# A change to a kernel

A Trainium2 kernel in Tile. Each change is traced through the code before it is run; then its result is given, and at the end why.

## The inputs

From the reference program:

~~~python
D_MODEL = 2048
BATCH = 1
SEQ = 256
DEPTH = 1
N_META = 16
ATTN_HEADS = 8
ATTN_HEAD_DIM = 128
D_ATTN = ATTN_HEADS * ATTN_HEAD_DIM
D_SSM = D_MODEL // 2
SSM_GROUP = 16
SSM_GROUPS = D_SSM // SSM_GROUP
SSM_STATE = 64
D_FF = 5632
CONV_WIDTH = 3
Q_BLOCK = 128
EPS = 1e-6
IN_SPLITS = [D_ATTN, D_ATTN, D_ATTN, ATTN_HEADS, D_SSM, D_MODEL, D_MODEL]
N_IN = sum(IN_SPLITS)
IN_OFFSETS = [int(o) for o in np.cumsum(IN_SPLITS)[:-1]]
kernel_name = "hybrid_s5_forgetting_attn_convffn"
_drawn_inputs = setup_inputs
def setup_inputs(seed: int = 0) -> dict:
    key = jax.random.key(seed)
    ks = jax.random.split(key, 24)
    nrm = lambda k, s, sc: jax.random.normal(k, s, jnp.float32) * sc
    Dp = DEPTH
    n_idx = jnp.arange(SSM_STATE, dtype=jnp.float32)
    return {
        "x": nrm(ks[0], (BATCH, SEQ, D_MODEL), 1.0),
        "meta": nrm(ks[1], (N_META, D_MODEL), 1.0),
        "g_mix": 1.0 + nrm(ks[2], (Dp, D_MODEL), 0.01),
        "w_in": nrm(ks[3], (Dp, D_MODEL, N_IN), D_MODEL ** -0.5),
        "b_f": jax.random.uniform(ks[4], (Dp, ATTN_HEADS), jnp.float32, 1.0, 6.0),
        "lam_re": -0.5 + nrm(ks[5], (Dp, SSM_GROUPS, SSM_STATE), 0.01),
        "lam_im": math.pi * n_idx + nrm(ks[6], (Dp, SSM_GROUPS, SSM_STATE), 0.01),
        "log_dt": jax.random.uniform(ks[7], (Dp, SSM_GROUPS), jnp.float32, math.log(1e-3), math.log(1e-1)),
        "b_re": nrm(ks[8], (Dp, SSM_GROUPS, SSM_STATE, SSM_GROUP), (2 * SSM_GROUP) ** -0.5),
        "b_im": nrm(ks[9], (Dp, SSM_GROUPS, SSM_STATE, SSM_GROUP), (2 * SSM_GROUP) ** -0.5),
        "c_re": nrm(ks[10], (Dp, SSM_GROUPS, SSM_GROUP, SSM_STATE), (2 * SSM_STATE) ** -0.5),
        "c_im": nrm(ks[11], (Dp, SSM_GROUPS, SSM_GROUP, SSM_STATE), (2 * SSM_STATE) ** -0.5),
        "d_skip": nrm(ks[12], (Dp, D_SSM), 1.0),
        "w_glu": nrm(ks[13], (Dp, D_SSM, 2 * D_MODEL), D_SSM ** -0.5),
        "w_attn_o": nrm(ks[14], (Dp, D_ATTN, D_MODEL), D_ATTN ** -0.5),
        "w_out": nrm(ks[15], (Dp, D_MODEL, D_MODEL), D_MODEL ** -0.5),
        "g_ffn": 1.0 + nrm(ks[16], (Dp, D_MODEL), 0.01),
        "w_up": nrm(ks[17], (Dp, D_MODEL, 2 * D_FF), D_MODEL ** -0.5),
        "conv_w": nrm(ks[18], (Dp, CONV_WIDTH, D_FF), CONV_WIDTH ** -0.5),
        "conv_b": nrm(ks[19], (Dp, D_FF), 0.01),
        "w_down": nrm(ks[20], (Dp, D_FF, D_MODEL), D_FF ** -0.5),
        "g_final": 1.0 + nrm(ks[21], (D_MODEL,), 0.01),
    }
def setup_inputs(seed=0):
    import zlib
    import numpy as np
    out = dict(_drawn_inputs(seed))
    spreads = {}
    factors = {'g_mix': 8.0,
     'lam_re': 64.0,
     'lam_im': 38.68,
     'log_dt': 38.832,
     'b_re': 54.008,
     'b_im': 53.864,
     'c_re': 54.44,
     'c_im': 54.864,
     'g_ffn': 32.797,
     'conv_b': 45.794,
     'g_final': 30.56}
    for name, (base, spread) in spreads.items():
        noise = np.random.default_rng([zlib.crc32(name.encode()), seed]).standard_normal(out[name].shape)
        drawn = base * np.exp(spread * noise) if base else spread * noise
        out[name] = __import__('jax').numpy.asarray(drawn.astype(out[name].dtype))
    for name, factor in factors.items():
        out[name] = (out[name] * factor).astype(out[name].dtype)
    return out
~~~

## The kernel

This version passes the check below. Parts that the changes do not touch are left out, as marked.

~~~python
import math
from collections import deque
import numpy as np
import concourse.bass as bass
import concourse.tile as tile
from concourse import mybir
F32 = mybir.dt.float32
F32R = mybir.dt.float32r
I32 = mybir.dt.int32
AF = mybir.ActivationFunctionType
ALU = mybir.AluOpType
PSUM = bass.MemoryType.PSUM
DRAM = bass.MemoryType.DRAM
P = 128
D = 2048
KT = D // P
L = 272
T0 = 14
NT = L - T0
NO = 256
H = 8
QB = 86
QN = 3
S_T = 32
NJ = L // 2
J0 = T0 // 2
NY = NJ - J0
DFF = 5632
FT = DFF // P
EPS = 1e-6
UNIT = 1024
C_GMIX, C_GFFN, C_CW, C_CB, C_DSK, C_LR, C_LI, C_LDT, C_BF, N_PRM = 0, 16, 32, 164, 208, 216, 248, 280, 312, 313
K_ID, K_M16, K_GL, K_SEL, K_ONE, N_CST = 0, 128, 256, 258, 266, 394
U_B = 16
U_GB = U_B + 48
U_AO = U_GB + 32
U_GA = U_AO + 16
U_GLU = U_GA + 32
U_OUT = U_GLU + 32
U_UP = U_OUT + 32
U_DN = U_UP + 4 * FT
N_UNITS = U_DN + 2 * FT
def hybrid_block(tc, hT, wall, wf, prm, cst, bc, gfin, out):
    nc = tc.nc
    V, A, G, PE = nc.vector, nc.scalar, nc.gpsimd, nc.tensor
    pools = {}
    def open_pool(key, **kw):
        cm = tc.tile_pool(name=key, **kw)
        pools[key] = (cm, cm.__enter__())
        return pools[key][1]
    def close_pool(key):
        pools.pop(key)[0].__exit__(None, None, None)
    sched = tc.manual_schedule()
    sched.__enter__()
    const = open_pool("const", bufs=1)
    dram = open_pool("dram", bufs=1, space=DRAM)
    wpool = open_pool("wpool", bufs=1)
    apool = open_pool("apool", bufs=1, side="right")
    LOAD_AHEAD, CAST_AHEAD = 6, 2
# ... lines 60 to 63 left out
    st = {}
    def dv(n=1):
        for _ in range(n):
            if dvq:
                popped[0] += 1
                dvq.popleft()()
    def load(i, parts=1):
        if i >= N_UNITS or i in raws:
            return
        raws[i] = wpool.tile([P, UNIT], F32, tag="raw", name=f"raw{i}", bufs=4)
        n = UNIT // parts
        for c in range(parts):
            nc.sync.dma_start(raws[i][:, c * n:(c + 1) * n], wall[i][:, c * n:(c + 1) * n])
    def cast(i, parts=1):
        if i >= N_UNITS:
            return
        w = raws.pop(i)
        hi = wpool.tile([P, UNIT], F32R, tag="hi", name=f"hi{i}", bufs=3)
        lo = wpool.tile([P, UNIT], F32R, tag="lo", name=f"lo{i}", bufs=3)
        if parts == 1:
            A.copy(hi, w)
        cuts = [0, 344, 688, UNIT] if dvq else [0, UNIT]
        if parts > 1:
            cuts = list(range(0, UNIT + 1, UNIT // parts))
        for a, b in zip(cuts, cuts[1:]):
            if parts > 1:
                A.copy(hi[:, a:b], w[:, a:b])
            V.tensor_sub(lo[:, a:b], w[:, a:b], hi[:, a:b].bitcast(F32))
            dv()
        his[i], los[i] = hi, lo
    csb = const.tile([P, N_CST], F32, name="csb")
    psb = const.tile([P, N_PRM], F32, name="psb")
    ident = csb[:, K_ID:K_ID + P]
    glm = csb[:, K_GL:K_GL + 2]
    ones = csb[:, K_ONE:K_ONE + P]
    hgH = apool.tile([P, KT, L], F32R, name="hgH")
    hgL = apool.tile([P, KT, L], F32R, name="hgL")
    rstd = const.tile([P, L], F32, name="rstd")
    ssq = const.tile([P, L], F32, name="ssq")
    def newton_rsqrt(dst, src, pool, n, tag, emit=lambda f: f()):
        p = dst.shape[0]
        x, nh, t = (pool.tile([p, n], F32, name=tag + c) for c in "xht")
        bi = pool.tile([p, n], I32, name=tag + "i")
        emit(lambda: V.tensor_scalar(x, src, 1.0 / D, EPS, ALU.mult, ALU.add))
        emit(lambda: V.tensor_single_scalar(bi, x.bitcast(I32), 1, ALU.logical_shift_right))
        emit(lambda: V.tensor_scalar(nh, x, -0.5, None, ALU.mult))
        emit(lambda: V.tensor_scalar(dst.bitcast(I32), bi, -1.0, 1597463007.0, ALU.mult, ALU.add))
        for _ in range(3):
            emit(lambda: V.tensor_mul(t, dst, dst))
            emit(lambda: V.tensor_mul(t, t, nh))
            emit(lambda: V.scalar_tensor_tensor(dst, t, 1.5, dst, ALU.add, ALU.mult))
    mix = open_pool("mix", bufs=1)
    agH = mix.tile([P, H, NT], F32R, name="agH")
    agL = mix.tile([P, H, NT], F32R, name="agL")
    gb = mix.tile([P, KT, NT], F32, name="gb")
    fq = mix.tile([QB, QN, H], F32, name="fq")
    nF_d = dram.tile([H, L], F32, name="nF_d")
    ssm = open_pool("ssm", bufs=1)
    u = ssm.tile([P, 8, 2, NJ], F32, name="u")
    acoef = ssm.tile([P, 4, S_T], F32, name="acoef")
    Bc = ssm.tile([P, 2, S_T, 2, 16], F32, name="Bc")
    Cc = ssm.tile([P, 2, S_T, 2, 16], F32, name="Cc")
    K0 = ssm.tile([P, 8, P], F32, name="K0")
# ... lines 127 to 129 left out
    h = pro.tile([P, KT, L], F32, name="h")
    wfs = pro.tile([P, KT, 32], F32, name="wfs")
    bcs = pro.tile([P, 4, S_T, 16], F32, name="bcs")
    cp = open_pool("coef", bufs=1, side="right")
    nc.scalar.dma_start(psb, prm)
    nc.sync.dma_start(h[:, 0:1, :], hT[:, 0:1, :])
    load(0, 4)
    nc.sync.dma_start(h[:, 1:2, :], hT[:, 1:2, :])
    load(1)
    nc.sync.dma_start(h[:, 2:5, :], hT[:, 2:5, :])
    load(2)
    nc.sync.dma_start(h[:, 5:10, :], hT[:, 5:10, :])
    load(3)
    nc.sync.dma_start(h[:, 10:16, :], hT[:, 10:16, :])
    def hg_prep(kt):
        if kt >= KT:
            return
        g = psb[:, C_GMIX + kt:C_GMIX + kt + 1]
        A.activation(hgH[:, kt, :], h[:, kt, :], AF.Copy, scale=g)
        V.scalar_tensor_tensor(hgL[:, kt, :], h[:, kt, :], g, hgH[:, kt, :].bitcast(F32),
                               ALU.mult, ALU.subtract)
        sq = pro.tile([P, L], F32, tag="sq", name=f"sq{kt}", bufs=2)
        A.activation(sq if kt else ssq, h[:, kt, :], AF.Square)
        if kt:
            V.tensor_add(ssq, ssq, sq)
    class Coef:
        def __init__(self, pool, p, n, tag):
            self.pool, self.p, self.n, self.tag, self.k, self.spare = pool, p, n, tag, 0, []
        def new(self):
            if self.spare:
                return self.spare.pop()
            self.k += 1
            return self.pool.tile([self.p, self.n], F32, name=f"{self.tag}{self.k}")
        def free(self, *ts):
            self.spare.extend(ts)
        def ts(self, x, s1, o1, s2=None, o2=None, dst=None):
            r = self.new() if dst is None else dst
            if s2 is None:
                dvq.append(lambda: V.tensor_scalar(r, x, s1, None, o1))
            else:
                dvq.append(lambda: V.tensor_scalar(r, x, s1, s2, o1, o2))
            return r
        def tt(self, x, y, op, dst=None):
            r = self.new() if dst is None else dst
            dvq.append(lambda: V.tensor_tensor(r, x, y, op))
            return r
        def stt(self, x, s, o1, y, o2, dst=None):
            r = self.new() if dst is None else dst
            dvq.append(lambda: V.scalar_tensor_tensor(r, x, s, y, o1, o2))
            return r
        def recip(self, x):
            dvq.append(lambda: V.reciprocal(x, x))
        def horner(self, x, cs):
            q = self.ts(x, cs[0], ALU.mult)
            for c in cs[1:]:
                self.stt(q, c, ALU.add, x, ALU.mult, dst=q)
            return q
        def exp_parts(self, x):
            magic = 12582912.0 + 127.0
            x = self.ts(x, -87.0, ALU.max, 88.0, ALU.min)
            t = self.ts(x, 1.4426950408889634, ALU.mult, magic, ALU.add)
            k = self.ts(t, -magic, ALU.add)
            r = self.stt(k, -0.693359375, ALU.mult, x, ALU.add, dst=x)
            self.stt(k, 2.12194440e-4, ALU.mult, r, ALU.add, dst=r)
            self.free(k)
            em1 = self.horner(r, [1.0 / math.factorial(n) for n in range(8, 0, -1)])
            self.free(r)
            dvq.append(lambda: V.tensor_single_scalar(t.bitcast(I32), t.bitcast(I32), 23, ALU.logical_shift_left))
            return t, em1
        def exp(self, x):
            pw, em1 = self.exp_parts(x)
            self.free(pw)
            return self.stt(em1, 1.0, ALU.add, pw, ALU.mult, dst=em1)
    def queue_coefs():
# ... lines 204 to 207 left out
        c.tt(rd, l2, ALU.add, dst=rd)
# ... lines 209 to 218 left out
        s2 = c.tt(phi, phi, ALU.mult, dst=t)
# ... lines 220 to 227 left out
        c.tt(nr, mm1, ALU.add, dst=nr)
        aim = c.stt(cs_sn, 2.0, ALU.mult, mag, ALU.mult, dst=cs_sn)
        are = c.ts(nr, 1.0, ALU.add, dst=mm1)
        a2r, a2i = acoef[:, 0, :], acoef[:, 3, :]
        w = c.tt(aim, aim, ALU.mult, dst=mag)
        c.tt(are, are, ALU.mult, dst=a2r)
        c.tt(a2r, w, ALU.subtract, dst=a2r)
        c.ts(a2r, 1.0, ALU.mult, dst=acoef[:, 1, :])
        c.stt(are, 2.0, ALU.mult, aim, ALU.mult, dst=a2i)
        c.ts(a2i, -1.0, ALU.mult, dst=acoef[:, 2, :])
        zr = c.tt(nr, lr, ALU.mult)
        c.tt(aim, li, ALU.mult, dst=w)
        c.tt(zr, w, ALU.add, dst=zr)
        c.tt(zr, rd, ALU.mult, dst=zr)
        zi = c.tt(aim, lr, ALU.mult)
        c.tt(nr, li, ALU.mult, dst=w)
        c.tt(zi, w, ALU.subtract, dst=zi)
        c.tt(zi, rd, ALU.mult, dst=zi)
        c.tt(zr, are, ALU.mult, dst=rd)
        c.tt(zi, aim, ALU.mult, dst=w)
        ar = c.tt(rd, w, ALU.subtract, dst=rd)
        c.tt(zr, aim, ALU.mult, dst=w)
        ai = c.tt(zi, are, ALU.mult)
        c.tt(ai, w, ALU.add, dst=ai)
        def cmul(e, tag, dre, dim, xr, xi, yr, yi, conj):
            ca = cp.tile([P, S_T, 16], F32, name="ca" + tag)
            cb = cp.tile([P, S_T, 16], F32, name="cb" + tag)
            q = dvq.append if e is V else (lambda f: f())
            xr, xi = (x.unsqueeze(2).broadcast_to([P, S_T, 16]) for x in (xr, xi))
            q(lambda: e.tensor_tensor(ca, yr, xr, ALU.mult))
            q(lambda: e.tensor_tensor(cb, yi, xi, ALU.mult))
            q(lambda: e.tensor_tensor(dre, ca, cb, ALU.add if conj else ALU.subtract))
            q(lambda: e.tensor_tensor(ca, yi, xr, ALU.mult))
            q(lambda: e.tensor_tensor(cb, yr, xi, ALU.mult))
            q(lambda: e.tensor_tensor(dim, ca, cb, ALU.subtract if conj else ALU.add))
        G.tensor_copy(Cc[:, 0, :, 1, :], bcs[:, 2])
        G.tensor_scalar(Cc[:, 1, :, 1, :], bcs[:, 3], -1.0, None, ALU.mult)
        dvq.append(lambda: cmul(G, "c", Cc[:, 0, :, 0, :], Cc[:, 1, :, 0, :], are, aim,
                                Cc[:, 0, :, 1, :], Cc[:, 1, :, 1, :], True))
        dvq.append(lambda: cmul(G, "a", Bc[:, 0, :, 0, :], Bc[:, 1, :, 0, :], ar, ai, bcs[:, 0], bcs[:, 1], False))
        cmul(V, "b", Bc[:, 0, :, 1, :], Bc[:, 1, :, 1, :], zr, zi, bcs[:, 0], bcs[:, 1], False)
        dvq.append(lambda: st.update(coef=True))
    def bg_step(fine=False):
        for g in list(running):
            if fine and g is not st.get("fine"):
                continue
            try:
                next(g)
            except StopIteration:
                running.remove(g)
    def force(flag):
        while flag not in st:
            dv(2)
            bg_step()
    def forget_gen():
        pf = st["bg"].tile([P, 512], F32, tag="bg", name="pf")
        for r in range(4):
            for j in range(4):
                kt = 4 * r + j
                PE.matmul(pf[32 * j:32 * j + 32, :L], wfs[:, kt, :], h[:, kt, :], start=r == 0, stop=r == 3)
        fsb = fgp.tile([P, L], F32, name="fsb")
        A.copy(fsb, pf[:, :L])
        st["h_free"] = True
        yield
        pf2 = st["bg"].tile([P, 512], F32, tag="bg", name="pf2")
        PE.matmul(pf2[:H, :L], csb[:, K_SEL:K_SEL + H], fsb, start=True, stop=True)
        A.copy(fsb[:H], pf2[:H, :L])
        yield
        c = Coef(fgp, H, L, "fg")
        x = c.tt(fsb[:H], rstd[:H], ALU.mult)
        c.ts(x, psb[:H, C_BF:C_BF + 1], ALU.add, dst=x)
        na = c.stt(x, -1.0, ALU.mult, x, ALU.min)
        e = c.exp(na)
        s = c.ts(e, 2.0, ALU.add, dst=na)
        c.recip(s)
        c.tt(s, e, ALU.mult, dst=s)
        c.free(e)
        s2 = c.tt(s, s, ALU.mult)
        q = c.horner(s2, [1.0 / n for n in range(15, 1, -2)])
        c.stt(q, 1.0, ALU.add, s, ALU.mult, dst=q)
        c.ts(x, 0.0, ALU.min, dst=x)
        c.stt(q, -2.0, ALU.mult, x, ALU.add, dst=x)
        on, F = s, s2
        dvq.append(lambda: V.memset(on, 1.0))
        dvq.append(lambda: V.tensor_tensor_scan(F, on, x, 0.0, ALU.mult, ALU.add))
        nF = c.ts(F, -1.0, ALU.mult, dst=q)
        dvq.append(lambda: nc.sync.dma_start(nF_d, nF))
        dvq.append(lambda: st.update(F=True))
        while "F" not in st:
            yield
        yield
        pt = st["bg"].tile([P, 512], F32, tag="bg", name="pft")
        for i in range(QN):
            PE.transpose(pt[:QB, i * H:(i + 1) * H], F[:, T0 + QB * i:T0 + QB * (i + 1)], ident[:H, :H])
        yield
        A.copy(fq.rearrange("p i h -> p (i h)"), pt[:QB, :QN * H])
        close_pool("fgp")
        st["at"] = open_pool("at", bufs=1, side="right")
        st["forget"] = True
    def attn_gen(hh, q, k, v):
        while "forget" not in st:
            yield
        at, bg = st["at"], st["bg"]
        LK = [T0 + QB * (i + 1) for i in range(QN)]
        CH = [(0, LK[0]), (LK[0], LK[1]), (LK[1], LK[2])]
        fk = at.tile([QB, L], F32, tag="fk", name=f"fk{hh}", bufs=2)
        nc.sync.dma_start(fk, nF_d[hh:hh + 1, :].broadcast_to([QB, L]))
        sa = bg.tile([P, 512], F32, tag="bg", name=f"sa{hh}")
        sb = bg.tile([P, 512], F32, tag="bg", name=f"sb{hh}")
        sc = [sa[:QB, :LK[0]], sa[:QB, LK[0]:LK[0] + LK[1]], sb[:QB, :LK[2]]]
        for i in range(QN):
            PE.matmul(sc[i], q[:, QB * i:QB * (i + 1)], k[:, :LK[i]], start=True, stop=True)
        t = at.tile([QB, QN, L], F32, tag="t", name=f"t{hh}")
        for i in range(QN):
            A.activation(t[:, i, :LK[i]], sc[i], AF.Identity, bias=fq[:, i, hh:hh + 1])
        for i in range(QN):
            diag = t[:, i, LK[i] - QB:LK[i]]
            G.affine_select(diag, diag, pattern=[[-1, QB]], compare_op=ALU.is_ge, fill=-1e30,
                            base=0, channel_multiplier=1)
        pv = bg.tile([P, 512], F32, tag="bg", name=f"pv{hh}")
        for c, (a, b) in enumerate(CH):
            PE.transpose(pv[:b - a, c * P:(c + 1) * P], v[:, a:b], ident)
        st["S", hh] = True
        yield
        vT = at.tile([P, QN, P], F32, tag="vT", name=f"vT{hh}")
        n0 = CH[0][1]
        A.copy(vT[:n0, 0, :], pv[:n0, :P])
        A.copy(vT[:QB, 1:3, :].rearrange("p c d -> p (c d)"), pv[:QB, P:3 * P])
        nm = at.tile([QB, QN], F32, tag="nm", name=f"nm{hh}")
        rs = at.tile([QB, QN], F32, tag="rs", name=f"rs{hh}")
        pr = at.tile([QB, QN, L], F32, tag="pr", name=f"pr{hh}")
        for i in range(QN):
            V.tensor_tensor_reduce(out=t[:, i, :LK[i]], in0=t[:, i, :LK[i]], in1=fk[:, :LK[i]], scale=-1.0,
                                   scalar=3.0e38, op0=ALU.add, op1=ALU.min, accum_out=nm[:, i:i + 1])
            dv()
        for i in range(QN):
            A.activation(pr[:, i, :LK[i]], t[:, i, :LK[i]], AF.Exp, scale=-1.0, bias=nm[:, i:i + 1],
                         accum_out=rs[:, i:i + 1])
        yield
        V.reciprocal(rs, rs)
# ... lines 368 to 372 left out
        pa = bg.tile([P, 512], F32, tag="bg", name=f"pa{hh}")
        pb = bg.tile([P, 512], F32, tag="bg", name=f"pb{hh}")
# ... lines 375 to 378 left out
        pT = at.tile([P, 2, NT], F32, tag="pT", name=f"pT{hh}")
# ... lines 380 to 382 left out
        po = bg.tile([P, 512], F32, tag="bg", name=f"po{hh}")
# ... lines 384 to 391 left out
    def ssm_gen():
# ... lines 393 to 398 left out
        u2 = up.tile([P, 16, NJ], F32, name="u2")
# ... lines 400 to 405 left out
        Hs = st["hp"].tile([P, 2, S_T, NJ + 1], F32, name="Hs")
# ... lines 407 to 409 left out
        for t in range(16 + 3):
            if 0 <= t - 3 < 16:
                pr = t - 3
                for s2, pe_ in enumerate(pes[pr]):
                    A.copy(Hs[:, :, 2 * pr + s2, 1:], pe_[:, :2 * NJ].rearrange("p (r j) -> p r j", r=2))
                r = 64 * (pr % 2)
                V.tensor_mul(K0[r:r + 64, pr // 2, :].rearrange("p (a b) -> p a b", a=4),
# ... lines 417 to 420 left out
            if t < 16:
                bds[t] = up.tile([P, 2, 4, 2, 16], F32, tag="bd", name=f"bd{t}", bufs=3)
                for ri in range(2):
                    src = Bc[:, ri, 2 * t:2 * t + 2].rearrange("p s h c -> p (s h) c")
                    G.tensor_mul(bds[t][:, ri], src.unsqueeze(2).broadcast_to([P, 4, 2, 16]),
                                 glm.unsqueeze(1).unsqueeze(3).broadcast_to([P, 4, 2, 16]))
            if 0 <= t - 1 < 16:
                pt = st["bg"].tile([P, 512], F32, tag="bg", name=f"bt{t}")
                for ri in range(2):
                    PE.transpose(pt[:, ri * P:(ri + 1) * P], bds[t - 1][:, ri].rearrange("p a g c -> p (a g c)"), ident)
                bts[t - 1] = up.tile([P, 2, P], F32, tag="btS", name=f"btS{t}", bufs=2)
                A.copy(bts[t - 1].rearrange("p r n -> p (r n)"), pt[:, :2 * P])
            if 0 <= t - 2 < 16:
                pr = t - 2
                bt, bd = bts.pop(pr), bds.pop(pr)
                pes[pr] = []
                for s2 in range(2):
                    pe_ = st["bg"].tile([P, 512], F32, tag="bg", name=f"pe{t}_{s2}")
                    pes[pr].append(pe_)
                    rows = slice(64 * s2, 64 * s2 + 64)
                    for ri in range(2):
                        PE.matmul(pe_[:, ri * NJ:(ri + 1) * NJ], bt[rows, ri, :], u2[rows, pr, :], start=True, stop=True)
                for s2 in range(2):
                    s = 2 * pr + s2
                    r = 32 * (s % 4)
                    for ri in range(2):
                        rhs = Cc[:, ri, s, 1, :].unsqueeze(1).broadcast_to([P, 2, 16])
                        PE.matmul(pes[pr][0][r:r + 32, 2 * NJ:2 * NJ + 32],
                                  bd[:, ri, 2 * s2 + 1].rearrange("p g c -> p (g c)"), rhs,
                                  start=ri == 0, stop=ri == 1)
            yield
        close_pool("ssmu")
        sp = open_pool("scan", bufs=1)
        def step(j):
            pq = {}
            def g1():
                pq["p"] = sp.tile([P, 4, S_T], F32, tag="sp", name=f"sp{j}", bufs=2)
                V.tensor_mul(pq["p"][:, 0:2], Hs[:, :, :, j], acoef[:, 0:2])
                V.tensor_mul(pq["p"][:, 2:4], Hs[:, 1::-1, :, j], acoef[:, 2:4])
            def g2():
                pq["q"] = sp.tile([P, 2, S_T], F32, tag="sq", name=f"sq_{j}", bufs=2)
                V.tensor_add(pq["q"], pq["p"][:, 0:2], pq["p"][:, 2:4])
            def g3():
                V.tensor_add(Hs[:, :, :, j + 1], Hs[:, :, :, j + 1], pq["q"])
            return [g1, g2, g3]
        st["fine"] = None
        st["scan"] = True
        for j in range(1, NJ):
            dvq.extend(step(j))
        while dvq or "ao" not in st:
            yield
        del st["scan"]
        yield
        cts, pys, ys = {}, {}, {}
        for t in range(8 + 4):
            if t < 8:
                cts[t] = sp.tile([P, 2, 8, 2, 16], F32, tag="ct", name=f"ct{t}", bufs=2)
                for ri in range(2):
                    src = Cc[:, ri, 4 * t:4 * t + 4].rearrange("p s h c -> p (s h) c")
                    G.tensor_mul(cts[t][:, ri], src.unsqueeze(2).broadcast_to([P, 8, 2, 16]),
                                 glm.unsqueeze(1).unsqueeze(3).broadcast_to([P, 8, 2, 16]))
            if 0 <= t - 1 < 8:
                mt = t - 1
                ct = cts.pop(mt)
                py = st["bg"].tile([P, 512], F32, tag="bg", name=f"py{mt}")
                PE.matmul(py[:, 0:NY], K0[:, mt, :], u[:, mt, 0, J0:], start=True, stop=False)
                for ph in range(2):
                    for ri in range(2):
                        for s4 in range(4):
                            PE.matmul(py[32 * s4:32 * s4 + 32, ph * NY:(ph + 1) * NY],
                                      ct[:, ri, 2 * s4 + ph].rearrange("p g c -> p (g c)"),
                                      Hs[:, ri, 4 * mt + s4, J0 + ph:NJ + ph], start=ri == 0 and ph == 1, stop=ri == 1)
                pys[mt] = py
            if 0 <= t - 2 < 8:
                mt = t - 2
                y = sp.tile([P, 2, NY], F32, tag="y", name=f"y{mt}", bufs=3)
                V.scalar_tensor_tensor(y, u[:, mt, :, J0:], psb[:, C_DSK + mt:C_DSK + mt + 1],
                                       pys.pop(mt)[:, :NT].rearrange("p (h j) -> p h j", h=2), ALU.mult, ALU.add)
                w = sp.tile([P, 2, NY], F32, tag="w", name=f"w{mt}", bufs=3)
                A.activation(w, y, AF.Square)
                ys[mt] = (y, w)
            if 0 <= t - 3 < 8:
# ... lines 503 to 507 left out
            if 0 <= t - 4 < 8:
                mt = t - 4
                y, w = ys.pop(mt)
                V.tensor_mul(w, w, y)
                A.copy(agH[:, mt, :].rearrange("p (j h) -> p h j", h=2), w)
                V.tensor_sub(agL[:, mt, :].rearrange("p (j h) -> p h j", h=2), w,
                             agH[:, mt, :].rearrange("p (j h) -> p h j", h=2).bitcast(F32))
            yield
        close_pool("scan")
        close_pool("hp")
        st["ssm"] = True
    posts = deque()
    cur = [0]
    def rate(i):
        if "scan" in st:
            return -(-len(dvq) // max(1, U_GLU - 16 - i))
        return 7
    def begin_unit():
        i = cur[0]
        popped[0] = 0
        cast(i + CAST_AHEAD)
        load(i + LOAD_AHEAD)
        while posts and "rstd" in st:
            posts.popleft()()
            dv()
        n = rate(i)
        while dvq and popped[0] < n:
            dv()
        return his.pop(i), los.pop(i)
    def end_unit(post=None):
        bg_step()
        if post is not None:
            posts.append(post)
        cur[0] += 1
    def tile_mm(ps, xH, xL, kts, cols):
        n = cols.stop - cols.start
        for k0 in range(0, kts, 8):
            hi, lo = begin_unit()
            for kk in range(8):
                k = k0 + kk
                w = slice(kk * P, (kk + 1) * P)
                PE.matmul(ps[:, :n], hi[:, w], xH[:, k, cols], start=k == 0, stop=False)
                PE.matmul(ps[:, :n], hi[:, w], xL[:, k, cols], start=False, stop=False)
                PE.matmul(ps[:, :n], lo[:, w], xH[:, k, cols], start=False, stop=k == kts - 1)
                if kk == 3:
                    bg_step(True)
            if k0 + 8 < kts:
                end_unit()
    def mm_bank(name):
        return st["mm"].tile([P, 512], F32, tag="mm", name=name)
    psA = open_pool("psA", bufs=1, space=PSUM)
    pu = [psA.tile([P, 512], F32, name=f"pu{m}") for m in range(8)]
    hg_prep(0)
    cast(0, 4)
    load(4)
    hg_prep(1)
    cast(1)
    load(5)
    for kt in range(KT):
        hg_prep(kt + 2)
        if kt == 1:
            nc.scalar.dma_start(wfs, wf)
            nc.scalar.dma_start(csb, cst)
            nc.scalar.dma_start(bcs, bc)
            gm = psb[:, C_GMIX:C_GMIX + KT].unsqueeze(2).broadcast_to([P, KT, 32])
            queue_coefs()
        if kt == 6:
            dvq.appendleft(lambda: V.tensor_mul(wfs, wfs, gm))
        hi, lo = begin_unit()
        for m in range(8):
            w = slice(m * P, (m + 1) * P)
            PE.matmul(pu[m][:, :L], hi[:, w], hgH[:, kt, :], start=kt == 0, stop=False)
            PE.matmul(pu[m][:, :L], hi[:, w], hgL[:, kt, :], start=False, stop=False)
            PE.matmul(pu[m][:, :L], lo[:, w], hgH[:, kt, :], start=False, stop=kt == KT - 1)
        end_unit()
    half = L // 2
    for m in range(2):
        PE.matmul(pu[m][:, L:L + half], ones, ssq[:, m * half:(m + 1) * half], start=True, stop=True)
    ss2 = pro.tile([P, L], F32, name="ss2")
    for m in range(2):
        A.copy(ss2[:, m * half:(m + 1) * half], pu[m][:, L:L + half])
    for m in range(8):
        A.copy(u[:, m].rearrange("p h j -> p j h"), pu[m][:, :L].rearrange("p (j h) -> p j h", h=2))
    ops = []
    newton_rsqrt(rstd, ss2, pro, L, "nr", ops.append)
    ops.append(lambda: st.update(rstd=True))
    for m in range(8):
        um = u[:, m].rearrange("p h j -> p j h")
        ops.append(lambda um=um: V.tensor_mul(um, um, rstd.rearrange("p (j h) -> p j h", h=2)))
    ops.append(lambda: st.update(u=True))
    dvq.extendleft(reversed(ops))
    close_pool("psA")
    st["mm"] = open_pool("mm", bufs=3, space=PSUM, reuse_waits="tile")
    st["bg"] = open_pool("bg", bufs=5, space=PSUM, reuse_waits="tile")
    sg = ssm_gen()
    running.extend([forget_gen(), sg])
    def evac_scaled(dst, ps, cols, scale=None):
        def f():
            n = cols.stop - cols.start
            if scale is None:
                V.tensor_mul(dst, ps[:, :n], rstd[:, cols])
            else:
                V.scalar_tensor_tensor(dst, ps[:, :n], scale, rstd[:, cols], ALU.mult, ALU.mult)
        return f
    everything, tail = slice(0, L), slice(T0, L)
    for hh in range(H):
        if hh >= 2:
            force(("S", hh - 2))
        k = qp.tile([P, L], F32, tag="k", name=f"k{hh}", bufs=2)
        v = qp.tile([P, L], F32, tag="v", name=f"v{hh}", bufs=2)
        q = qp.tile([P, NT], F32, tag="q", name=f"q{hh}", bufs=2)
        for dst, cols, scale, nm in ((k, everything, None, "k"), (v, everything, None, "v"),
                                     (q, tail, P ** -0.5, "q")):
# ... lines 621 to 632 left out
    ga = ga_p.tile([P, KT, NT], F32, name="ga")
# ... lines 634 to 637 left out
        def f(m=m, ps=ps):
            V.tensor_mul(gb[:, m, :], ps[:, :NT], gb[:, m, :])
# ... lines 640 to 647 left out
    for m in range(KT):
        psa = mm_bank(f"ps_ya{m}")
        tile_mm(psa, agH, agL, H, slice(0, NT))
        def fa(m=m):
            A.activation(ga[:, m, :], ga[:, m, :], AF.Sigmoid)
# ... lines 653 to 655 left out
        def fb(m=m, psa=psa, psb_=psb_):
            s = ep.tile([P, NT], F32, tag="s", name=f"s{m}")
            A.activation(s, psb_[:, :NT], AF.Sigmoid)
            V.tensor_mul(ga[:, m, :], psa[:, :NT], ga[:, m, :])
            V.tensor_mul(s, s, ga[:, m, :])
            V.tensor_add(s, s, gb[:, m, :])
            A.copy(hgH[:, m, :NT], s)
            V.tensor_sub(hgL[:, m, :NT], s, hgH[:, m, :NT].bitcast(F32))
# ... lines 664 to 671 left out
    h2T = fpool.tile([P, 2, D], F32, name="h2T")
    mid = fpool.tile([P, FT, NO], F32, name="mid")
    gfb = fpool.tile([P, D], F32, name="gfb")
    nc.sync.dma_start(gfb, gfin.broadcast_to([P, D]))
    xpool = open_pool("xpool", bufs=1)
    h2H = xpool.tile([P, KT, NT], F32R, name="h2H")
    h2L = xpool.tile([P, KT, NT], F32R, name="h2L")
    hrs = {}
    def load_h(m):
        if m < KT:
            hrs[m] = xpool.tile([P, NT], F32, tag="hr", name=f"hr{m}", bufs=4)
            nc.sync.dma_start(hrs[m], hT[:, m, T0:])
    load_h(0)
    load_h(1)
    def transpose_gen(m, h2):
        pt = st["bg"].tile([P, 512], F32, tag="bg", name=f"ht{m}")
        yield
        for tt in range(2):
            PE.transpose(pt[:, tt * P:(tt + 1) * P], h2[:, 2 + tt * P:2 + (tt + 1) * P], ident)
        yield
        A.copy(h2T[:, :, m * P:(m + 1) * P], pt[:, :2 * P].rearrange("p (a b) -> p a b", a=2))
    for m in range(KT):
        load_h(m + 2)
        ps = mm_bank(f"ps_o{m}")
        tile_mm(ps, hgH, hgL, KT, slice(0, NT))
        def f(m=m, ps=ps):
            g = psb[:, C_GFFN + m:C_GFFN + m + 1]
            h2 = xpool.tile([P, NT], F32, tag="h2", name=f"h2_{m}", bufs=3)
            V.tensor_add(h2, ps[:, :NT], hrs.pop(m))
            A.activation(h2H[:, m, :], h2, AF.Copy, scale=g)
            V.scalar_tensor_tensor(h2L[:, m, :], h2, g, h2H[:, m, :].bitcast(F32), ALU.mult, ALU.subtract)
            if m:
                sq = xpool.tile([P, NT], F32, tag="sq", name=f"sq2_{m}", bufs=2)
                A.activation(sq, h2, AF.Square)
                V.tensor_add(ssq[:, :NT], ssq[:, :NT], sq)
            else:
                A.activation(ssq[:, :NT], h2, AF.Square)
            running.append(transpose_gen(m, h2))
        end_unit(f)
    while posts:
        posts.popleft()()
    close_pool("apool")
    def norm_gen():
        pn = st["bg"].tile([P, 512], F32, tag="bg", name="pn")
        PE.matmul(pn[:, :NT], ones, ssq[:, :NT], start=True, stop=True)
        st.pop("rstd")
        yield
        newton_rsqrt(rstd[:, :NT], pn[:, :NT], xpool, NT, "n2", dvq.append)
        dvq.append(lambda: st.update(rstd=True))
    mids = {}
    def mid_prep(k):
        if k < FT:
            mH = fpool.tile([P, NO], F32R, tag="mH", name=f"mH{k}", bufs=3)
            mL = fpool.tile([P, NO], F32R, tag="mL", name=f"mL{k}", bufs=3)
            A.copy(mH, mid[:, k, :])
            V.tensor_sub(mL, mid[:, k, :], mH.bitcast(F32))
            mids[k] = (mH, mL)
    for j in range(FT):
# ... lines 730 to 736 left out
        gs = xpool.tile([P, NT], F32, tag="gs", name=f"gs{j}", bufs=2)
        c0 = xpool.tile([P, NO], F32, tag="c0", name=f"c0_{j}", bufs=2)
        def fg_(j=j, psg=psg, gs=gs, c0=c0):
            cw = [psb[:, C_CW + t * FT + j:C_CW + t * FT + j + 1] for t in range(3)]
            V.tensor_mul(gs, psg[:, :NT], rstd[:, :NT])
            A.activation(c0, gs[:, 0:NO], AF.Identity, scale=cw[0], bias=psb[:, C_CB + j:C_CB + j + 1])
            V.scalar_tensor_tensor(c0, gs[:, 1:NO + 1], cw[1], c0, ALU.mult, ALU.add)
            V.scalar_tensor_tensor(c0, gs[:, 2:NO + 2], cw[2], c0, ALU.mult, ALU.add)
            A.activation(c0, c0, AF.Silu)
        end_unit(fg_)
        psu = mm_bank(f"ps_u{j}")
        tile_mm(psu, h2H, h2L, KT, slice(2, NT))
        def fu(j=j, psu=psu, c0=c0):
            V.tensor_mul(mid[:, j, :], psu[:, :NO], rstd[:, 2:NT])
            V.tensor_mul(mid[:, j, :], mid[:, j, :], c0)
        end_unit(fu)
    while posts:
        posts.popleft()()
    close_pool("bg")
    close_pool("mm")
    close_pool("xpool")
    yp = open_pool("yp", bufs=1)
    psO = open_pool("psO", bufs=1, space=PSUM, reuse_waits="tile")
    po = [[None] * 4 for _ in range(2)]
    for nb in (3, 2, 1, 0):
        for tt in range(2):
            po[tt][nb] = psO.tile([P, 512], F32, name=f"po{tt}_{nb}")
    R = 3
    first_late = N_UNITS - 2 * R
    late = {}
    def cast_late(i):
        w = yp.tile([P, UNIT], F32, tag="rawl", name=f"rawl{i}", bufs=2)
        nc.sync.dma_start(w, wall[i])
        hi = yp.tile([P, UNIT], F32R, name=f"hl{i}")
        lo = yp.tile([P, UNIT], F32R, name=f"ll{i}")
        A.copy(hi, w)
        V.tensor_sub(lo, w, hi.bitcast(F32))
        late[i] = hi, lo
    def down(o, k, t, hi, lo, c, last):
        mH, mL = mids[k]
        PE.matmul(o, mH[:, t], hi[:, c], start=k == 0, stop=False)
        PE.matmul(o, mH[:, t], lo[:, c], start=False, stop=False)
        PE.matmul(o, mL[:, t], hi[:, c], start=False, stop=last)
    tok = [slice(tt * P, (tt + 1) * P) for tt in range(2)]
    nxt = first_late
    for k in range(FT - R):
        mid_prep(k + 2)
        for half in range(2):
            i = cur[0]
            if i + CAST_AHEAD < first_late:
                cast(i + CAST_AHEAD)
            if i + LOAD_AHEAD < first_late:
                load(i + LOAD_AHEAD)
            if i >= first_late - 14 and (first_late - 1 - i) % 2 == 0 and nxt < N_UNITS:
                cast_late(nxt)
                nxt += 1
            while posts:
                posts.popleft()()
            hi, lo = his.pop(i), los.pop(i)
            for tt in range(2):
                for nb in range(2):
                    down(po[tt][2 * half + nb], k, tok[tt], hi, lo, slice(nb * 512, (nb + 1) * 512), False)
            end_unit()
        del mids[k]
    for k in range(FT - R + 2, FT):
        mid_prep(k)
    while nxt < N_UNITS:
        cast_late(nxt)
        nxt += 1
    for tt in range(2):
        sums = yp.tile([P, 4], F32, name=f"sums{tt}")
        tot = yp.tile([P, 1], F32, name=f"tot{tt}")
        r3 = yp.tile([P, 1], F32, name=f"r3{tt}")
        for nb in range(4):
            c = slice(nb * 512, (nb + 1) * 512)
            ch = slice((nb % 2) * 512, (nb % 2) * 512 + 512)
            for k in range(FT - R, FT):
                hi, lo = late[first_late + 2 * (k - FT + R) + nb // 2]
                down(po[tt][nb], k, tok[tt], hi, lo, ch, k == FT - 1)
            h3 = h2T[:, tt, c]
            V.tensor_add(h3, po[tt][nb], h3)
            sq = yp.tile([P, 512], F32, tag="sqf", name=f"sqf{tt}{nb}", bufs=2)
            A.activation(sq, h3, AF.Square, accum_out=sums[:, nb:nb + 1])
            V.tensor_mul(h3, h3, gfb[:, c])
        V.tensor_reduce(tot, sums, mybir.AxisListType.X, ALU.add)
        newton_rsqrt(r3, tot, yp, 1, f"n3{tt}")
        for nb in range(4):
            c = slice(nb * 512, (nb + 1) * 512)
            if nb % 2 == 0:
                V.tensor_scalar(h2T[:, tt, c], h2T[:, tt, c], r3, None, ALU.mult)
            else:
                A.activation(h2T[:, tt, c], h2T[:, tt, c], AF.Copy, scale=r3)
            nc.sync.dma_start(out[tok[tt], c], h2T[:, tt, c])
    for key in reversed(list(pools)):
        close_pool(key)
    sched.__exit__(None, None, None)
def _units(w):
    k, m = w.shape
    t = w.reshape(k // 1024, 8, P, m // P, P)
    return t.transpose(3, 0, 2, 1, 4).reshape(-1, P, UNIT)
def _cols(v):
    return np.asarray(v).reshape(-1, P).T
def _states(a):
    a = np.asarray(a)
    a = a.reshape((S_T, P) + a.shape[2:])
    return np.moveaxis(a, 0, 1)
def layout(x, meta, g_mix, w_in, b_f, lam_re, lam_im, log_dt, b_re, b_im, c_re, c_im, d_skip,
           w_glu, w_attn_o, w_out, g_ffn, w_up, conv_w, conv_b, w_down, g_final):
# ... lines 845 to 852 left out
    wall = np.concatenate([wu.reshape(KT, P, UNIT), _units(kvq), _units(wgb), _units(np.asarray(w_attn_o)[0]),
                           _units(wga), _units(glu), _units(np.asarray(w_out)[0]), _units(up),
                           np.asarray(w_down)[0].reshape(FT, P, 2, UNIT).transpose(0, 2, 1, 3).reshape(-1, P, UNIT)])
# ... lines 856 to 875 left out
_INS = ["hT", "wall", "wf", "prm", "cst", "bc", "gfin"]
def kernel(**inputs):
# ... lines 878 to 882 left out
    for name in _INS:
        a = np.ascontiguousarray(arrs[name])
        arrays[f"in_{name}_dram"] = a
        args.append(nc.dram_tensor(f"in_{name}_dram", a.shape, mybir.dt.from_np(a.dtype), kind="ExternalInput").ap())
    o = nc.dram_tensor("out_0_dram", (NO, D), F32, kind="ExternalOutput").ap()
# ... lines 888 to 892 left out
~~~

## The check

Each version is built for the chip and then run in the instruction-level simulator with its race detector on. The run must end, and the outputs must be finite and agree with the reference within bounds. A version can fail by a data race, a semaphore race, a deadlock, NaN or inf, wrong values, a read of memory that it has not written, or a refusal by the build. The simulator fills memory that was never written with NaN and refuses most reads of bytes that still belong to an earlier tile. Tile gives a tile its slot at its first write; tiles of one tag take their slots in the order in which the code first writes them, while other ready work may be reordered; a deadlock over slots is found when the kernel is built.

## Change 1, to the kernel above

~~~diff
--- before.py
+++ after.py
@@ -87,7 +87,7 @@
             cuts = list(range(0, UNIT + 1, UNIT // parts))
         for a, b in zip(cuts, cuts[1:]):
             if parts > 1:
-                A.copy(hi[:, a:b], w[:, a:b])
+                V.tensor_copy(hi[:, a:b], w[:, a:b])
             V.tensor_sub(lo[:, a:b], w[:, a:b], hi[:, a:b].bitcast(F32))
             dv()
         his[i], los[i] = hi, lo
@@ -148,6 +148,9 @@
         A.activation(hgH[:, kt, :], h[:, kt, :], AF.Copy, scale=g)
         V.scalar_tensor_tensor(hgL[:, kt, :], h[:, kt, :], g, hgH[:, kt, :].bitcast(F32),
                                ALU.mult, ALU.subtract)
+    def hg_square(kt):
+        if kt >= KT:
+            return
         sq = pro.tile([P, L], F32, tag="sq", name=f"sq{kt}", bufs=2)
         A.activation(sq if kt else ssq, h[:, kt, :], AF.Square)
         if kt:
@@ -521,7 +524,7 @@
     def rate(i):
         if "scan" in st:
             return -(-len(dvq) // max(1, U_GLU - 16 - i))
-        return 7
+        return 4 if i < 2 * U_B else 6
     def begin_unit():
         i = cur[0]
         popped[0] = 0
@@ -557,14 +560,20 @@
         return st["mm"].tile([P, 512], F32, tag="mm", name=name)
     psA = open_pool("psA", bufs=1, space=PSUM)
     pu = [psA.tile([P, 512], F32, name=f"pu{m}") for m in range(8)]
+    warm = const.tile([P, 1], F32, name="warm")
+    V.memset(warm, 0.0)
+    A.activation(warm, warm, AF.Square)
     hg_prep(0)
     cast(0, 4)
     load(4)
     hg_prep(1)
     cast(1)
     load(5)
+    hg_square(0)
+    hg_square(1)
     for kt in range(KT):
         hg_prep(kt + 2)
+        hg_square(kt + 2)
         if kt == 1:
             nc.scalar.dma_start(wfs, wf)
             nc.scalar.dma_start(csb, cst)
@@ -764,9 +773,14 @@
     R = 3
     first_late = N_UNITS - 2 * R
     late = {}
+    lraw = {}
+    def load_late(i):
+        if i < N_UNITS:
+            lraw[i] = yp.tile([P, UNIT], F32, tag="rawl", name=f"rawl{i}", bufs=2)
+            nc.sync.dma_start(lraw[i], wall[i])
     def cast_late(i):
-        w = yp.tile([P, UNIT], F32, tag="rawl", name=f"rawl{i}", bufs=2)
-        nc.sync.dma_start(w, wall[i])
+        load_late(i + 1)
+        w = lraw.pop(i)
         hi = yp.tile([P, UNIT], F32R, name=f"hl{i}")
         lo = yp.tile([P, UNIT], F32R, name=f"ll{i}")
         A.copy(hi, w)
@@ -779,6 +793,7 @@
         PE.matmul(o, mL[:, t], hi[:, c], start=False, stop=last)
     tok = [slice(tt * P, (tt + 1) * P) for tt in range(2)]
     nxt = first_late
+    load_late(nxt)
     for k in range(FT - R):
         mid_prep(k + 2)
         for half in range(2):
@@ -803,30 +818,50 @@
     while nxt < N_UNITS:
         cast_late(nxt)
         nxt += 1
-    for tt in range(2):
-        sums = yp.tile([P, 4], F32, name=f"sums{tt}")
+    def finish_block(tt, nb, o, c, k):
+        h3 = h2T[:, tt, c]
+        V.tensor_add(h3, o, h3)
+        n = c.stop - c.start
+        sq = yp.tile([P, 512], F32, tag="sqf", name=f"sqf{tt}{k}", bufs=2)
+        A.activation(sq[:, :n], h3, AF.Square, accum_out=sums[tt][:, k:k + 1])
+        V.tensor_mul(h3g[tt][:, c], h3, gfb[:, c])
+    def finish_norm(tt):
         tot = yp.tile([P, 1], F32, name=f"tot{tt}")
         r3 = yp.tile([P, 1], F32, name=f"r3{tt}")
+        ops = [lambda: V.tensor_reduce(tot, sums[tt], mybir.AxisListType.X, ALU.add)]
+        newton_rsqrt(r3, tot, yp, 1, f"n3{tt}", ops.append)
         for nb in range(4):
             c = slice(nb * 512, (nb + 1) * 512)
-            ch = slice((nb % 2) * 512, (nb % 2) * 512 + 512)
+            e = nc.sync if nb % 2 else nc.scalar
+            def f(c=c, nb=nb):
+                if nb % 2:
+                    V.tensor_scalar(h3g[tt][:, c], h3g[tt][:, c], r3, None, ALU.mult)
+                else:
+                    A.activation(h3g[tt][:, c], h3g[tt][:, c], AF.Copy, scale=r3)
+                nc.sync.dma_start(out[tok[tt], c], h3g[tt][:, c])
+            ops.append(f)
+        return ops
+    sums = [yp.tile([P, 5], F32, name=f"sums{tt}") for tt in range(2)]
+    h3g = [yp.tile([P, D], F32, name=f"h3g{tt}") for tt in range(2)]
+    later = []
+    for tt in range(2):
+        V.memset(sums[tt], 0.0)
+        blocks = [(nb, 0, 512) for nb in range(4)]
+        if tt:
+            blocks[3:] = [(3, 0, 256), (3, 256, 512)]
+        for k_, (nb, a, b) in enumerate(blocks):
+            c = slice(nb * 512 + a, nb * 512 + b)
+            ch = slice((nb % 2) * 512 + a, (nb % 2) * 512 + b)
             for k in range(FT - R, FT):
                 hi, lo = late[first_late + 2 * (k - FT + R) + nb // 2]
-                down(po[tt][nb], k, tok[tt], hi, lo, ch, k == FT - 1)
-            h3 = h2T[:, tt, c]
-            V.tensor_add(h3, po[tt][nb], h3)
-            sq = yp.tile([P, 512], F32, tag="sqf", name=f"sqf{tt}{nb}", bufs=2)
-            A.activation(sq, h3, AF.Square, accum_out=sums[:, nb:nb + 1])
-            V.tensor_mul(h3, h3, gfb[:, c])
-        V.tensor_reduce(tot, sums, mybir.AxisListType.X, ALU.add)
-        newton_rsqrt(r3, tot, yp, 1, f"n3{tt}")
-        for nb in range(4):
-            c = slice(nb * 512, (nb + 1) * 512)
-            if nb % 2 == 0:
-                V.tensor_scalar(h2T[:, tt, c], h2T[:, tt, c], r3, None, ALU.mult)
-            else:
-                A.activation(h2T[:, tt, c], h2T[:, tt, c], AF.Copy, scale=r3)
-            nc.sync.dma_start(out[tok[tt], c], h2T[:, tt, c])
+                down(po[tt][nb][:, a:b], k, tok[tt], hi, lo, ch, k == FT - 1)
+            finish_block(tt, nb, po[tt][nb][:, a:b], c, k_)
+            for _ in range(5):
+                if later:
+                    later.pop(0)()
+        later = finish_norm(tt)
+    for f in later:
+        f()
     for key in reversed(list(pools)):
         close_pool(key)
     sched.__exit__(None, None, None)
~~~

### Trace

1. Hunks, in order.
 - `cast`: for `parts > 1`, `hi` is written by `V.tensor_copy` rather than `A.copy` (tags `hi`, `lo`; only `cast(0, 4)`).
 - `hg_prep` is split; `hg_square` takes tag `sq`, `ssq`.
 - `rate`: 7 becomes 4 below unit 32, then 6 (the drain of `dvq`).
 - `warm`: a new const tile, a V memset and an in-place ACT Square; `hg_square` calls are added.
 - `load_late`/`lraw`: the DMA of tag `rawl` (2 slots) moves one unit ahead.
 - Tail: `finish_block`, `finish_norm`, `sums` [P,5], new `h3g` 2×[P,2048], bank `po[1][3]` split at column 256, `later` queue.

2. `V.tensor_copy(hi[:, a:b], w[:, a:b])`: F32 to F32R, SBUF to SBUF. VectorE already writes F32R in `V.tensor_sub(lo...)`, so the operand kind is legal. `lo = w - hi` is taken from whatever `hi` received, so any rounding difference is absorbed. Four pieces of 256 columns cover 0..1024. The V-to-V dependency through `hi` gets its wait from Tile.

3. `hg_square`. Is `ssq` written before it is added to? The calls run 0, 1, then kt+2 = 2..15 in the loop; kt=0 writes `ssq` by Square and kt=1 adds. `sq0` is allocated and never written, hence takes no slot. The last read of `h` there is kt=13's call with 15, before `ss2` and the reuse of `h` after `st["h_free"]`. Apart from those adds, nothing reads `ssq` earlier than the `ones` matmuls. The order holds.

4. `warm`: the memset writes all of [P,1], then Square reads and writes it. The bytes are written before they are read, and no one else uses them.

5. `rate`. Which tile could starve for want of pops? In `begin_unit` posts run only once `"rstd" in st`, and each of the k, v and q posts frees one of 3 `mm` slots. `ops` puts 13 newton operations plus the flag at the front, 14 entries. Unit 16: `cast` does 3 `dv`, the loop tops up to 4. Units 16, 17, 18 give 12; at unit 19 `cast` pops 3 more, so the flag appears before that unit's post loop. Tile k uses units 16–17, v 18–19, q 20–21 (two units each, KT=16). So k's post is emitted at unit 19, while only two `mm` tiles are live. No fourth tile is written before a slot's reader.

6. The same hunk and the generators. With about 60 pops by unit 15, where a rate of 7 allowed about 105, more coefficient entries remain. Is something then read before being computed? `while "F" not in st: yield`, `while "forget" not in st` and `force(("S", hh - 2))` gate by flag; `force` does `dv(2)` and `bg_step()` until the flag is set, so an undrained queue is drained there. The product `wfs*gm` is put at the front by `appendleft` at kt=6 and is popped in unit 6, well before `forget_gen`'s first matmul after unit 16.

7. Does slower draining put more `bg` tiles in flight than 5? `forget` now probably lands inside the force at hh=2, so attn 0 and 1 can start in the same round. Ssm holds two `pe_` across a yield; attn0 holds `pv0`; attn1 then takes `sa`, `sb`: five. The A activations on `sc[i]` consume those before `pv1` is written, in the same step. The count fits the printed part. The later halves of `attn_gen` (`pa`, `pb`, `po`) and the start of `ssm_gen` are left out, as are the pool openings there; they cannot be counted.

8. `load_late`. Does the slot chain close? `load_late(nxt)` writes raw0. `cast_late(0)` loads raw1 into the second slot, then reads raw0. `cast_late(1)` loads raw2, which needs raw0's slot; raw0's two readers (`A.copy`, `V.tensor_sub`) are already emitted. Last: `load_late(N_UNITS)` is stopped by `if i < N_UNITS`, and `lraw.pop` for N_UNITS−1 finds the entry made by the previous call. The triggering condition gives 7 chances for 6 units; names come in order.

9. The early DMA sits on the sync queue ahead of the down loop's loads. It may wait for bytes that `xpool` held, that is, for the end of the up phase. Those matmuls use units whose loads were issued earlier (`LOAD_AHEAD` = 6), so nothing it waits for sits behind it on the queue. No cycle.

10. Space in the tail, in bytes per partition. Const about 5040; wpool 4·4096 + 6·4096 = 40960; fpool 16384 + 45056 + 8192 + 6144 = 75776; yp 8192 + 12·4096 + 4096 + 16384 = 77824 plus under 1 KiB of small tiles. About 200,000. In the FFN-up phase the passing kernel held xpool of about 50,500 where yp now is, and before that `apool` beside it (34,816), about 207,000 in all with the same pools below. The Trainium skill gives about 208 KiB (212,992) usable; the new tail lies below the earlier peak. It fits.

11. Split bank. Blocks for tt=1: nb 0, 1, 2 full, then (3,0,256), (3,256,512). `ch` = 512..768 and 768..1024; `c` = 1536..1792 and 1792..2048. Correct columns of weights, output and gain. `down` has `start=k == 0` with k = 41..43, so no start clears the bank; the bits set by earlier full-width matmuls make every half accumulate. The skill's PSUM page says `last_mm` has no observable effect, so the stop on the first half is harmless to the second.

12. Is V's read of columns 0..256 exposed to PE writing 256..512 of the same bank? The skill's PSUM page says a collision goes by bank and quadrant, not by address, so this pair would collide if unordered. Both are slices of one tile `po[1][3]`, and Tile serializes any same-bank pair of two engines within a tensor, so PE waits for `V.tensor_add(h3, o, h3)`. Closed by the shared tile.

13. `sums`: memset 0 over 5 columns; tt=0 fills 0..3, column 4 stays 0, and the reduce over five is the same sum. tt=1 fills 0..4. `sq[:, :n]` is written at width n and never read beyond it. `h3g[tt][:, c]` is fully written by the four or five blocks before the scale.

14. `later`. `ops` holds 1 + 13 + 4 = 18 entries. Late binding: `tt` is `finish_norm`'s argument, `c`, `nb` are defaults, newton's names are local per call, so no closure sees tt=1. In tt=1, five blocks pop up to 25, so all 18 are emitted before `later` is replaced; the second list runs after the loop. The reduce of `sums[0]` is emitted after all four of its Squares. Order inside is reduce, newton, scale, DMA. `e` is unused; all stores go out on sync. `h3g` is not reused by another tile.

15. Mids: 41, 42, 43 live in 3 slots, as needed by the reordered blocks; `late` holds all 12 tiles.

16. Weighing: no printed line yields a fault. The riskiest new access is the read of half of `po[1][3]` beside PE writes, closed by same-tensor bank ordering. The residual doubt is the changed interleaving of generators through left-out lines, which could show as a build deadlock. The forecast is a pass.

Verdict before the run: it passes the check (chance of passing: 77 in 100).

### Result

The version deadlocked.

~~~text
DeadlockException: Deadlock detected!
Tile raw34_1763 (needed by I-1764, InstDMACopy from kernel.py::76) is waiting for a slot of tag 'raw' of pool 'wpool' (bufs=4); all of that tag's slots are held by raw30_1179, raw31_1216, raw32_1253, raw33_1290.
Tile t1_1738 (needed by I-1739, InstActivation from kernel.py::345) is waiting for a slot of tag 't' of pool 'at' (bufs=1); all of that tag's slots are held by t0_1714.
Tile pv1_1751 (needed by I-1752, InstMatmult from kernel.py::352) is waiting for a slot of tag 'bg' of pool 'bg' (bufs=5); all of that tag's slots are held by pe15_0_1697, pe15_1_1700, pv0_1727, sa1_1733, sb1_1734.
If the tiles on a line above must be live at the same time, raise bufs= for their tag or give some of them another tag.
  line 923, in kernel: with tile.TileContext(nc) as tc:
~~~

## Trying a fix

Pool `at` has one slot for tag `t`. I-1739, head 1's Identity activation, wants it for t1_1738 while t0_1714 holds it. The reads of t0, the reduce and the Exp, are emitted only after head 0's first `yield`, and Exp then queues on ScalarE behind I-1739. `pv1` cannot evict `sa1` and `sb1`, which the stuck activations read; raw34 waits on raw30, whose cast is also queued behind. The lower `rate` delays "forget", likely into `force(("S", 0))` before unit 28, so both waiting generators start in one `bg_step` round. Step 7 saw that round but counted only `bg`. A repair must order the heads. Since `vT`, `pr` and `pT` also have one slot and their last uses are partly unprinted, each head waits until the previous one is fully emitted; the new rate stays.

~~~diff
--- before.py
+++ after.py
@@ -328,5 +328,5 @@
         st["at"] = open_pool("at", bufs=1, side="right")
         st["forget"] = True
-    def attn_gen(hh, q, k, v):
+    def attn_steps(hh, q, k, v):
         while "forget" not in st:
             yield
@@ -393,4 +393,9 @@
         dv()
         st["attn", hh] = True
+    def attn_gen(hh, q, k, v):
+        while hh and ("chain", hh - 1) not in st:
+            yield
+        yield from attn_steps(hh, q, k, v)
+        st["chain", hh] = True
     def ssm_gen():
         while "coef" not in st or "h_free" not in st or "u" not in st:
~~~

Head 1 now emits nothing until every instruction of head 0 stands before it, so single slots of `t`, `vT`, `nm`, `rs`, `pr` and `pT` always have their last uses ahead. `force` still ends, because heads finish in order and it steps the generators itself. No tile is added. The risks are an unprinted line that counts rounds instead of waiting for a flag, the interleaving with `ssm_gen` in `bg`, and a fault in the changed tail hidden so far. Chance of passing: 80 in 100.

The patched version stopped with an error in the simulator.

~~~text
RuntimeError: I-17032: start=False matmul into po1_3_15227 outside an open accumulation group in that PSUM bank (none started, already stopped, or the data belongs to another group): missing start=True?
~~~

### A second try, on top of the first

The first cause held: the slot deadlock is gone, and a fault that it hid now shows, in the split of `po[1][3]`. I-17032 writes po1_3_15227 with `start=False`. In `down`, the block (3, 0, 256) passes `k == FT - 1` as `last`, so its ninth matmul, at k = 43, closes the bank's accumulation group. Block (3, 256, 512) then begins at k = 41 with `start=False`, and no group is open. Steps 11 and 12 weighed the written bits and the collision, but the check also follows the stop. This repair uses one stop, after every column's last product. Dropping only the first stop would let VectorE read an open group, which nothing printed shows the check to accept. So all nine matmuls run at full width once, while `finish_block` still takes two halves.

~~~diff
--- before.py
+++ after.py
@@ -857,8 +857,8 @@
         for k_, (nb, a, b) in enumerate(blocks):
             c = slice(nb * 512 + a, nb * 512 + b)
-            ch = slice((nb % 2) * 512 + a, (nb % 2) * 512 + b)
-            for k in range(FT - R, FT):
+            ch = slice((nb % 2) * 512, (nb % 2) * 512 + 512)
+            for k in range(FT - R, FT) if a == 0 else ():
                 hi, lo = late[first_late + 2 * (k - FT + R) + nb // 2]
-                down(po[tt][nb][:, a:b], k, tok[tt], hi, lo, ch, k == FT - 1)
+                down(po[tt][nb], k, tok[tt], hi, lo, ch, k == FT - 1)
             finish_block(tt, nb, po[tt][nb][:, a:b], c, k_)
             for _ in range(5):
~~~

Each of the eight banks now gets nine full-width late matmuls and one stop, as in the passing kernel, and both halves of `po[1][3]` are read only after that stop. The second half has `a` = 256, so it issues no matmul and adds nothing twice. No tile or space is added. What is left to doubt is the end of the tail, `sums` with five columns, `h3g` and `later`, which steps 13 and 14 traced without a fault. Chance of passing: 91 in 100.

The patched version passed the check.

The run confirms that the `t` slot deadlock and the accumulation-group error are both gone; the patched version was not run on a chip. The patch cures both for the check. Waiting for a whole head rests partly on left-out uses of `vT`, `pr` and `pT`; a shorter wait was not tried. The lines that start the heads' generators are left out too. The first try says that a repair must order the heads, which is too strong as a rule: where there is room for them, more slots for each tag that the heads share is another way, also not tried. Its reads of `t0` after the first `yield` are only the last ones, since `G.affine_select` reads the tile before it. Given up are the interleaving of the instructions of two attention heads and the separate matmuls for the halves of `po[1][3]`. `finish_block` keeps its two halves.

## Why change 1 failed

The last reader of a one-slot tile must not stand behind the next tile's first write on an in-order queue, or depend on something that does. Here both the last reader, the Exp, and that first write are on ScalarE, whose instructions `tc.manual_schedule()` keeps in the order written. The kernel before the change drained 7 entries per unit, which likely set `forget` before the second head's generator existed, so the heads started in different rounds.

The second fault has another rule. In this kernel the simulator follows the accumulation groups in a PSUM bank quadrant by quadrant: a matmul with `start=False` needs a group that is open there, and `stop=True` closes it on the quadrants written. For the check, where the simulator follows the groups in this way, columns that share a bank, a quadrant and a group therefore need one stop there, after the last product of all of them. Before the change each late bank was written at full width with a single stop. As step 11 notes, `last_mm` has no observable effect on trn2, so here the check is stricter than the written bits.

On a chip. At the first fault the build stops while the instructions are being ordered, so no program exists and nothing reaches a chip. The build stops while the instructions are being ordered, so no program exists and nothing reaches a chip.

The build stops while the instructions are being ordered, so no program exists and nothing reaches a chip.

The trace in hindsight. Step 7 went wrong. It foresaw that `forget` "probably lands inside the force at hh=2, so attn 0 and 1 can start in the same round", and its count of five `bg` tiles was sound. It then closed with "The A activations on `sc[i]` consume those before `pv1` is written", assuming that those activations could run. Their destination was never checked: `t` has no `bufs` of its own, and `at` is opened with `bufs=1`.

Step 6 asked whether something is read before it is computed. Its flags gate when the generators may start, but no printed line gates the second head behind the first, and that question was not put.

Step 11 called the stop on the first half "harmless to the second". It took this from what the chip does with `last_mm`, and the simulator refused the second half's first matmul. Step 12 asked only about a collision.

Step 16 is false where it says that "no printed line yields a fault": the one-slot `t`, the `yield` and the two generators are printed, and so are the stop and the `start=False` of the split bank. It ranked the right bank as riskiest, but for the read beside the writes. Its residual doubt, a build deadlock from the changed interleaving, was the right one, but it was laid on left-out lines.

To carry over. When a change slows the queue that releases several waiting generators, write out the round in which they all start. For every tag they share, check that when a tile needs a slot that is held, the last reader of the tile in it neither stands behind the new tile's first write on an in-order queue nor depends on something that does. When a change splits the columns of a PSUM bank in the middle of an accumulation, check also that the group's one stop comes after the last matmul of every part.
